# A change to a kernel

A Trainium2 kernel in raw Bass. Each change is traced through the code before it is run; then its result is given, and at the end why.

## The inputs

From the reference program:

~~~python
D_MODEL = 2048
BATCH = 1
SEQ = 256
DEPTH = 1
CHUNK = 64
N_MIXERS = 3
HEAD_DIM = 64
ROPE_THETA = 10000.0
MAX_START_FRAME = 4096
RMS_EPS = 1e-6
SUBLN_EPS = 1e-5
MASK_VALUE = -1e30
SWA_WINDOW = 128
SWA_WINDOW_CHUNKS = SWA_WINDOW // CHUNK
SWA_Q_HEADS = D_MODEL // HEAD_DIM
SWA_KV_HEADS = 8
SWA_GROUP = SWA_Q_HEADS // SWA_KV_HEADS
DIFF_HEADS = D_MODEL // (2 * HEAD_DIM)
DIFF_Q_BLOCK = 128
RWKV_HEAD = 64
RWKV_HEADS = D_MODEL // RWKV_HEAD
RWKV_DECAY_LORA = 96
RWKV_AAA_LORA = 96
RWKV_GATE_LORA = 256
RWKV_LNX_EPS = 64e-5
FFN_HIDDEN = ((8 * D_MODEL // 3 + 255) // 256) * 256
N_SWA_LAYERS = (DEPTH + N_MIXERS - 1) // N_MIXERS
N_DIFF_LAYERS = (DEPTH + N_MIXERS - 2) // N_MIXERS
N_RWKV_LAYERS = DEPTH // N_MIXERS
kernel_name = "hybrid_swa_diff_rwkv7_adaln_sandwich"
~~~

The reference program's inputs, by name, type and shape:

~~~text
x: float32 [1, 256, 2048]
c: float32 [1, 2048]
positions: int32 [1, 256]
mod_w: float32 [1, 2048, 12288]
mod_b: float32 [1, 12288]
norm_g: float32 [1, 4, 2048]
ffn_w_in: float32 [1, 2048, 11264]
ffn_w_out: float32 [1, 5632, 2048]
swa_w_qkv: float32 [1, 2048, 3072]
swa_w_o: float32 [1, 2048, 2048]
swa_sinks: float32 [1, 32]
diff_w_qkv: float32 [0, 2048, 6144]
diff_w_o: float32 [0, 2048, 2048]
diff_lambda: float32 [0, 4, 64]
diff_subln_g: float32 [0, 128]
rwkv_mu: float32 [0, 6, 2048]
rwkv_w_rkv: float32 [0, 3, 2048, 2048]
rwkv_w_o: float32 [0, 2048, 2048]
rwkv_w0: float32 [0, 2048]
rwkv_w1: float32 [0, 2048, 96]
rwkv_w2: float32 [0, 96, 2048]
rwkv_a0: float32 [0, 2048]
rwkv_a1: float32 [0, 2048, 96]
rwkv_a2: float32 [0, 96, 2048]
rwkv_g1: float32 [0, 2048, 256]
rwkv_g2: float32 [0, 256, 2048]
rwkv_k_k: float32 [0, 2048]
rwkv_k_a: float32 [0, 2048]
rwkv_r_k: float32 [0, 32, 64]
rwkv_lnx_g: float32 [0, 2048]
rwkv_lnx_b: float32 [0, 2048]
~~~

## The kernel

This version passes the check below. Parts that the changes do not touch are left out, as marked.

~~~python
from contextlib import ExitStack
import concourse.bass as bass
from concourse import mybir
P = 128
F32 = mybir.dt.float32
F32R = mybir.dt.float32r
I32 = mybir.dt.int32
ACT = mybir.ActivationFunctionType
ALU = mybir.AluOpType
AX = mybir.AxisListType
D = 2048
T = 256
HB = T // P
KT = D // P
N = 512
NB = D // N
# ... lines 17 to 26 left out
RMS_EPS = 1e-6
# ... lines 28 to 31 left out
MP = 2
# ... lines 33 to 40 left out
def after(q, s, n=1):
    return q + (s + n) // 4, (s + n) % 4
def build(nc, x, cT, pos, invf, mod_w, modbT, gT, w_qkv, w_o, sinks, w_in, w_out, out):
    with ExitStack() as ctx:
        def sb(name, shape, dt=F32):
            return ctx.enter_context(nc.sbuf_tensor(name, shape, dt))
        def sem(name):
            return ctx.enter_context(nc.semaphore(name))
# ... lines 49 to 53 left out
        hThi = sb("hThi", [P, KT, T], F32R)
        hTlo = sb("hTlo", [P, KT, T], F32R)
# ... lines 56 to 60 left out
        modT = sb("modT", [P, 6 * KT])
        acol = sb("acol", [P, KT])
# ... lines 63 to 68 left out
        ssq = sb("ssq", [P, HB, NB])
        stat = sb("stat", [P, 16])
        rstd = sb("rstd", [P, 8])
# ... lines 72 to 79 left out
        ctx.enter_context(nc.sbuf_tensor("arena", [P, 80 * 256], F32))
# ... lines 81 to 87 left out
        oThi = at("oThi", 0, [P, KT, T], F32R)
        oTlo = at("oTlo", 16, [P, KT, T], F32R)
# ... lines 90 to 100 left out
        x1 = at("x1", 48, [P, HB, D])
        grow = at("grow", 64, [P, D])
        diag1 = at("diag1", 72, [P, 8, P])
        junk = at("junk", 76, [P, N])
        hf = at("hf", 76, [P, 2, 4 * P])
# ... lines 106 to 109 left out
        ps = ctx.enter_context(nc.psum_tensor("ps", [P, 8, N], F32))
        w_loaded = [sem(f"w_loaded{s}") for s in range(WRING)]
        hi_done, lo_done, lop_done = sem("hi_done"), sem("lo_done"), sem("lop_done")
        pe_done = sem("pe_done")
        m_loaded = [sem(f"m_loaded{s}") for s in range(MRING)]
        acc_step = sem("acc_step")
        joined, reduced, mod_added = sem("joined"), sem("reduced"), sem("mod_added")
        c_in, k_in, x_in, x1_in = sem("c_in"), sem("k_in"), sem("x_in"), sem("x1_in")
        consts = sem("consts")
        id_zero, id_done = sem("id_zero"), sem("id_done")
        silu_c = sem("silu_c")
        setup = sem("setup")
        sines = sem("sines")
        tables = sem("tables")
        xsq, xms, xrs, xn, xt, nT_done = (sem(n) for n in ("xsq", "xms", "xrs", "xn", "xt", "nT_done"))
        a1, hf_done, hhi_done, h_ready = (sem(n) for n in ("a1", "hf_done", "hhi_done", "h_ready"))
        half_done, half_evac = sem("half_done"), sem("half_evac")
        rope_a, rope_b, rope_c = sem("rope_a"), sem("rope_b"), sem("rope_c")
        zeros, k_staged, v_staged = sem("zeros"), sem("k_staged"), sem("v_staged")
        qk_pe, qT_done, kT_done = sem("qk_pe"), sem("qT_done"), sem("kT_done")
        sc_pe, sc_read, rmax, m_ready, es_sum, es_done = (
            sem(n) for n in ("sc_pe", "sc_read", "rmax", "m_ready", "es_sum", "es_done"))
        p_exp, den_sum, r_ready, p_act, p_pool = (
            sem(n) for n in ("p_exp", "den_sum", "r_ready", "p_act", "p_pool"))
# ... lines 134 to 142 stand in the diff
        y2_half, y2sq, y2ms, y2rs, y2_step, stored = (
            sem(n) for n in ("y2_half", "y2sq", "y2ms", "y2rs", "y2_step", "stored"))
        MCOL0, MCOL, MCOL2 = 6, 5, 7
        block = ctx.enter_context(nc.Block())
        @block.sync
        def _(sp):
            def load_w(q, s, src, first=False):
                if not first:
                    for done in (hi_done, lo_done, lop_done):
                        sp.wait_ge(done, 4 * q + s - 3)
                sp.dma_start(raw[:, s], src).then_inc(w_loaded[s], 16)
            def load_m(n, j, col=None, first=False):
                if not first:
                    sp.wait_ge(acc_step, MP * (MPN * n + j - 3))
                c = n if col is None else col
                src = mod_w.rearrange("(j t p) n -> j p t n", p=P, t=MP)[j][:, :, bass.ds(c * N, N)]
                sp.dma_start(mraw[:, j % 4], src).then_inc(m_loaded[j % 4], 16)
            def block_src(w, r, col):
                return w.rearrange("(r t p) n -> r p t n", p=P, t=WP)[r][:, :, bass.ds(col, N)]
            sp.dma_start(ccol[:, :], cT).then_inc(c_in, 16)
            def load_first_w(g):
                load_w(g // 4, g % 4, block_src(w_qkv, g // 3, (D, D + KVW, 0)[g % 3]), first=g < 4)
# ... lines 165 to 206 left out
            for b in range(HB):
                sp.dma_start(x1[:, b], x[b * P:(b + 1) * P, :]).then_inc(x1_in, 16)
# ... lines 209 to 225 left out
            with sp.Fori(0, FT // 4) as i:
                for s in range(4):
                    src = w_out.rearrange("(k s p) (a n) -> s p k a n", p=P, s=4, n=N)[s][:, bass.ds(i, 1)]
                    load_w(G_F2 // 4 + i, s, src)
            for b in range(HB):
                for e in range(2):
                    sp.wait_ge(y2_step, 6 * b + 4 + e + 1)
                    cs = slice(e * D // 2, (e + 1) * D // 2)
# ... lines 234 to 236 left out
        def _(act):
            A = nc.scalar.activation
            def hi(q, s):
                act.wait_ge(w_loaded[s], 16 * (q + 1))
                if not (isinstance(q, int) and 4 * q + s < SRING):
                    act.wait_ge(pe_done, 4 * q + s - 1)
                A(whi[:, s % 2], raw[:, s], ACT.Copy).then_inc(hi_done, 1)
# ... lines 244 to 250 left out
            for b in range(HB):
                A(nT[:, 8 * b:8 * b + 8].rearrange("p k t -> p (k t)"), x0[:, b], ACT.Square,
                  accum_out=ssq[:, b, 0:1]).then_inc(xsq, 1)
# ... lines 254 to 264 left out
            def half_ready(sig, count, q, b):
                if b == 0:
                    act.wait_ge(sig, count)
                else:
                    act.wait_ge(pe_done, 4 * q + 4)
            for c in range(4):
                act.wait_ge(hf_done, c + 1)
                A(hThi[:, 4 * c:4 * c + 4], nT[:, 4 * c:4 * c + 4], ACT.Copy).then_inc(hhi_done, 1)
                for g in range(3 * c, 3 * c + 3):
                    hi(g // 4, g % 4)
            for e, dst in enumerate((qs, vr, qs)):
                for b in range(HB):
                    act.wait_ge(half_done if b == 0 else pe_done, e + 1 if b == 0 else 10 + e)
                    if e == 2 and b == 0:
                        act.wait_ge(rope_c, 1)
                    A(dst[:, b], ps[:, 2 * e + b], ACT.Copy).then_inc(half_evac, 1)
                if e == 0:
                    hi(3, 0)
            def probs(i, u, between=None):
                act.wait_ge(m_ready, 2 * i + u + 1)
                for b in range(HB):
                    for h in range(4):
                        s = s0[:, u, h] if b == 0 else s1[:, u, h, CHUNK:]
                        p = A(s, s, ACT.Exp, bias=negm[:, u, b, h:h + 1], scale=SCALE,
                              accum_out=den[:, u, b, h:h + 1])
# ... lines 290 to 293 left out
                A(esink[:, u], esink[:, u], ACT.Exp).then_inc(es_done, 1)
# ... lines 295 to 300 left out
            def pT_out(i):
                for u in range(2):
                    for part in range(3):
                        act.wait_ge(pt_pe, 6 * i + 3 * u + part + 1)
                        A(pT[:, u, part].rearrange("p h t -> p (h t)"), ps[:, 3 + 2 * u + part if part else 2 + u],
                          ACT.Copy).then_inc(pt_act, 1)
            def oT_out(i):
                for u in range(2):
                    act.wait_ge(pv_pe, 2 * i + u + 1)
                    A(oThi[:, bass.ds(4 * i + 2 * u, 2)].rearrange("p a t -> p (a t)"), ps[:, 6 + u],
                      ACT.Copy).then_inc(oThi_done, 1)
            def attention(i, first, last):
# ... lines 313 to 317 left out
                if not first:
                    act.wait_ge(rope_c, i + 2)
                    pT_out(i - 1)
                hi(*after(q, 2))
                for e in range(2):
                    act.wait_ge(qk_pe, 3 * i + e + 1)
                    A(qT[:, 2 * e:2 * e + 2].rearrange("p a t -> p (a t)"), ps[:, 2 + e],
                      ACT.Copy).then_inc(qT_done, 1)
                act.wait_ge(qk_pe, 3 * i + 3)
                A(kT[:].rearrange("p u t -> p (u t)"), ps[:, 4], ACT.Copy).then_inc(kT_done, 1)
                if not first:
                    oT_out(i - 1)
                hi(*after(q, 3))
                probs(i, 0)
                if last:
                    probs(i, 1)
                    return
                def evac_q(b):
                    half_ready(half_done, i + 4, q, b)
                    A(qs[:, b], ps[:, b], ACT.Copy).then_inc(half_evac, 1)
                act.wait_ge(rope_c, i + 2)
                evac_q(0)
                probs(i, 1, between=lambda: evac_q(1))
# ... lines 341 to 350 stand in the diff
            attention(3, False, True)
            normalise(3)
            pT_out(3)
            oT_out(3)
            evac_y(0)
            def grow_evac(rnd, b0, n0):
                for e in range(2):
                    act.wait_ge(diag_pe, n0 + 2 * rnd + e + 1)
                    A(grow[:, (2 * rnd + e) * N:(2 * rnd + e + 1) * N], ps[:, b0 + e],
                      ACT.Copy).then_inc(grow_done, 1)
            with act.Fori(1, 3) as w:
# ... lines 362 to 391 stand in the diff
                              ps[:, 6].rearrange("p (k t) -> p k t", t=P), ACT.Copy).then_inc(guT_done, 1)
                        if u == 0 and s == 3:
                            if not first:
                                act.wait_ge(gu_done, 2 * i)
                            for b in range(HB):
                                half_ready(f_half, 2 * i + 1, q, b)
                                A(sg[:, b], ps[:, b], ACT.Silu).then_inc(silu_done, 1)
                        if tail and u == 1 and s in (0, 2):
                            grow_evac(s // 2, 4, 4)
            def gk(i, s):
                act.wait_ge(pe_done, G_F2 + 4 * i + s - 3)
                if isinstance(i, int) and i == 0 and s == 0:
                    act.wait_ge(guT_done, 2 * (FB - 1))
                A(hThi[:, s], guT[:, bass.ds(4 * i + s, 1)].rearrange("p k t -> p (k t)"),
                  ACT.Copy).then_inc(gk_hi, 1)
            f1(0, True, False)
            with act.Fori(1, FB - 1) as i:
                f1(i, False, False)
            f1(FB - 1, False, True)
            act.wait_ge(gu_pe, 2 * FB - 1)
            A(guT[:, 4 * FB - 4:4 * FB, 0:P], ps[:, 6].rearrange("p (k t) -> p k t", t=P),
              ACT.Copy).then_inc(guT_done, 1)
# ... lines 414 to 427 left out
            for b in range(HB):
                act.wait_ge(y2_half, b + 1)
                A(guT[:, 8 * b:8 * b + 8].rearrange("p k t -> p (k t)"),
                  ps[:, 4 * b:4 * b + 4].rearrange("p a n -> p (a n)"), ACT.Square,
                  accum_out=stat[:, 2 + b:3 + b]).then_inc(y2sq, 1)
        @block.vector
        def _(dve):
            V = nc.vector
            def lo(q, s):
                dve.wait_ge(hi_done, 4 * q + s + 1)
                V.tensor_tensor(wlo[:, s % 2, 0:2], raw[:, s, 0:2], whi[:, s % 2, 0:2].bitcast(F32),
                                ALU.subtract).then_inc(lo_done, 1)
            def mod(n, j, a, waits):
# ... lines 441 to 443 left out
                for t in range(MP):
                    k = MP * j + t
                    c = ccol[:, k:k + 1]
                    if k < 2:
                        ins = V.tensor_scalar(acc[:, a, t], mraw[:, j % 4, t], c, None, ALU.mult)
                    else:
                        dve.wait_ge(acc_step, KT * n + k - 1)
                        ins = V.scalar_tensor_tensor(acc[:, a, t], mraw[:, j % 4, t], c, acc[:, a, t],
                                                     ALU.mult, ALU.add)
                    ins.then_inc(acc_step, 1)
            def mod_add(n, bank=MCOL):
                dve.wait_ge(reduced, n + 1)
                V.tensor_tensor(modT[:, bass.ds(4 * n, 4)], ps[:, bank, 0:4], mbias[:, bass.ds(4 * n, 4)],
                                ALU.add).then_inc(mod_added, 1)
            count = [0]
            def link(ins):
                count[0] += 1
                ins.then_inc(setup, 1)
                dve.wait_ge(setup, count[0])
# ... lines 463 to 491 left out
            def modulate(c):
# ... lines 493 to 502 left out
                for k in range(4 * c, 4 * c + 4):
                    ins = V.tensor_scalar(nT[:, k], nT[:, k], acol[:, k:k + 1], modT[:, k:k + 1],
# ... lines 505 to 554 left out
            def max_and_sinks(i):
                def second(u):
                    V.tensor_tensor(s1[:, u, :, CHUNK:].rearrange("p (e m) k -> p e m k", e=2),
                                    ps[:, 4 + 2 * u:6 + 2 * u, 0:6 * CHUNK].rearrange("p e (m k) -> p e m k", m=2),
                                    mask[:].unsqueeze(1).unsqueeze(1).broadcast_to([P, 2, 2, 3 * CHUNK]),
                                    ALU.add).then_inc(sc_read, 1)
                def first_half(u):
                    V.tensor_tensor(s0[:, u].rearrange("p (e m) k -> p e m k", e=2),
                                    ps[:, 2:4, u * 256:(u + 1) * 256].rearrange("p e (m k) -> p e m k", m=2),
                                    mask[:, CHUNK:].unsqueeze(1).unsqueeze(1).broadcast_to([P, 2, 2, P]),
                                    ALU.add).then_inc(sc_read, 1)
# ... lines 566 to 571 left out
                for u in range(2):
                    dve.wait_ge(sc_read, 4 * i + 2 * u + 2)
                    V.tensor_reduce(mx[:, u, 0], s0[:, u], AX.X, ALU.max).then_inc(rmax, 1)
                    V.tensor_reduce(mx[:, u, 1], s1[:, u, :, CHUNK:], AX.X, ALU.max).then_inc(rmax, 1)
# ... lines 576 to 581 left out
                    V.tensor_tensor(esink[:, u].rearrange("p b h -> p (b h)"),
                                    negm[:, u].rearrange("p b h -> p (b h)"),
                                    sinkp[:, bass.ds(16 * i + 8 * u, 8)], ALU.add).then_inc(es_sum, 1)
            def denominator(i, u):
                dve.wait_ge(p_exp, 2 * i + u + 1)
                dve.wait_ge(es_done, 2 * i + u + 1)
                V.tensor_tensor(den[:, u], den[:, u], esink[:, u], ALU.add).then_inc(den_sum, 1)
                dve.wait_ge(den_sum, 2 * i + u + 1)
                V.reciprocal(den[:, u], den[:, u]).then_inc(r_ready, 1)
            def oT_lo(i):
                for u in range(2):
                    dve.wait_ge(oThi_done, 2 * i + u + 1)
                    V.tensor_tensor(oTlo[:, bass.ds(4 * i + 2 * u, 2)].rearrange("p a t -> p (a t)"), ps[:, 6 + u],
                                    oThi[:, bass.ds(4 * i + 2 * u, 2)].rearrange("p a t -> p (a t)").bitcast(F32),
                                    ALU.subtract).then_inc(oT_ready, 1)
            def attention(i, first, last):
                q = 3 + i
                m1, m2 = 9 + 2 * i, 10 + 2 * i
                def m(which, *js):
                    for j in js:
                        n = m1 - 1 + which
                        mod(n, j, which % 2, n - 1)
                turned = rope_parts(1 + i, 2 * (3 + i), qr[:])
                next(turned)
# ... lines 606 to 618 stand in the diff
                m(2, 0)
                if not first:
                    oT_lo(i - 1)
                mod_add(m1)
                m(2, 1, 2, 3)
                max_and_sinks(i)
                lo(*after(q, 3))
                m(2, 4)
                denominator(i, 0)
                m(2, 5)
                if last:
# ... lines 630 to 638 left out
            mod_add(16)
            for j in range(4, 8):
                mod(17, j, 1, 16)
            V.tensor_tensor(vcol[:, :], modT[:, 2 * KT:3 * KT], gcol[:, 1], ALU.mult).then_inc(vc, 1)
            with dve.Fori(1, 3) as w:
                for s, js in enumerate(((0, 1), (2, 3, 4), (5, 6, 7), ())):
                    lo(*after(6 + w, s))
                    if s == 0:
                        mod_add(16 + w)
                    for j in js:
                        mod(17 + w, j, 0, 17 + w)
            mod_add(19)
# ... lines 651 to 705 stand in the diff
                                          ps[:, 7].rearrange("p (k t) -> p k t", t=P)).then_inc(guT_done, 1)
                        if with_mod:
                            for j in F_MOD[4 * u + s]:
                                mod(GT_F - 1 + i, j, 0, GT_F - 1 + i)
                if with_mod:
                    mod_add(GT_F - 1 + i)
                for b in range(HB):
                    if b == 0:
                        dve.wait_ge(f_half, 2 * i + 2)
                    else:
                        dve.wait_ge(pe_done, 4 * (q + 1) + 4)
                    dve.wait_ge(silu_done, 2 * i + b + 1)
                    V.tensor_tensor(gu[:, b], sg[:, b], ps[:, 2 + b], ALU.mult).then_inc(gu_done, 1)
            def gk_low(i, s):
                dve.wait_ge(gk_hi, 4 * i + s + 1)
                V.tensor_tensor(hTlo[:, s], guT[:, bass.ds(4 * i + s, 1)].rearrange("p k t -> p (k t)"),
                                hThi[:, s].bitcast(F32), ALU.subtract).then_inc(gk_lo, 1)
            f1(0, True, False, False)
            with dve.Fori(1, 5) as i:
                f1(i, False, True, False)
            dve.wait_ge(mod_added, 24)
            dve.wait_ge(diag_done, 2)
            V.tensor_tensor(vcol[:, :], modT[:, 5 * KT:6 * KT], gcol[:, 3], ALU.mult).then_inc(vc, 1)
# ... lines 729 to 732 left out
            V.tensor_copy(guT[:, 4 * FB - 4:4 * FB, P:2 * P],
                          ps[:, 7].rearrange("p (k t) -> p k t", t=P)).then_inc(guT_done, 1)
# ... lines 735 to 747 left out
            for b in range(HB):
                dve.wait_ge(y2sq, b + 1)
                V.tensor_scalar(stat[:, 10 + b:11 + b], stat[:, 2 + b:3 + b], 1.0 / D, RMS_EPS, ALU.mult,
                                ALU.add).then_inc(y2ms, 1)
                dve.wait_ge(y2rs, b + 1)
                for e in range(4):
                    cs = slice(e * N, (e + 1) * N)
                    V.scalar_tensor_tensor(guT[:, 16 + 2 * e:18 + 2 * e].rearrange("p k t -> p (k t)"),
                                           ps[:, 4 * b + e], rstd[:, 4 + b:5 + b], grow[:, cs], ALU.mult,
                                           ALU.mult).then_inc(y2_step, 1)
                for e in range(2):
                    cs = slice(e * D // 2, (e + 1) * D // 2)
                    dve.wait_ge(y2_step, 6 * b + 2 * e + 2)
                    V.tensor_tensor(x1[:, b, cs], x1[:, b, cs],
                                    guT[:, 16 + 4 * e:20 + 4 * e].rearrange("p k t -> p (k t)"),
                                    ALU.add).then_inc(y2_step, 1)
        @block.gpsimd
        def _(pool):
            G = nc.gpsimd
            def lo(q, s):
                pool.wait_ge(hi_done, 4 * q + s + 1)
                G.tensor_tensor(wlo[:, s % 2, 2:4], raw[:, s, 2:4], whi[:, s % 2, 2:4].bitcast(F32),
                                ALU.subtract).then_inc(lop_done, 1)
            def inv_root(dst, src, done):
                G.tensor_tensor(dst, src, mhalf[:, :], ALU.pow).then_inc(done, 1)
            G.memset(ident[:, :], 0.0).then_inc(id_zero, 1)
# ... lines 774 to 780 left out
            def join(n, a):
                pool.wait_ge(acc_step, KT * (n + 1))
                G.tensor_tensor(acc[:, a, 0], acc[:, a, 0], acc[:, a, 1], ALU.add).then_inc(joined, 1)
            def rope(n, half_count):
                pool.wait_ge(half_evac, half_count)
                x4 = qs[:].rearrange("p b (h d) -> p b h d", d=HD)
                t4 = rtmp[:].rearrange("p b (h d) -> p b h d", d=HD)
                for a, b in ((0, HALF), (HALF, 0)):
                    G.tensor_tensor(t4[:, :, :, a:a + HALF], x4[:, :, :, b:b + HALF],
                                    ropeS[:, :, a:a + HALF].unsqueeze(2).broadcast_to([P, HB, 8, HALF]),
                                    ALU.mult).then_inc(rope_b, 1)
# ... lines 792 to 805 left out
            def normalise(i, u):
                pool.wait_ge(r_ready, 2 * i + u + 1)
                G.tensor_tensor(s0[:, u], s0[:, u], den[:, u, 0].unsqueeze(2).broadcast_to([P, 4, P]),
                                ALU.mult).then_inc(p_pool, 1)
                if u == 0:
                    p = s1[:, u, :, CHUNK:]
                    G.tensor_tensor(p, p, den[:, u, 1].unsqueeze(2).broadcast_to([P, 4, 3 * CHUNK]),
                                    ALU.mult).then_inc(p_pool, 1)
            def attention(i, first, last):
# ... lines 815 to 829 left out
                if first:
                    pool.wait_ge(half_evac, 4)
# ... lines 832 to 835 left out
                lo(*after(q, 3))
                normalise(i, 0)
                if last:
# ... lines 839 to 845 left out
            def diagonals(dst, rnd):
                for k in range(8):
                    ins = G.tensor_scalar(dst[:, k], ident[:, :], vcol[:, 8 * rnd + k:8 * rnd + k + 1], None,
                                          ALU.mult)
                ins.then_inc(diag_done, 1)
            with pool.Fori(1, 3) as w:
                for s in range(4):
                    lo(*after(6 + w, s))
                    if s == 2:
                        join(17 + w, 0)
            pool.wait_ge(vc, 1)
            diagonals(diag1, 0)
            for s in range(2):
# ... lines 859 to 882 stand in the diff
            diagonals(diag3, 0)
            for s in range(2):
                lo(*after(11 + 2 * (FB - 1), s))
            pool.wait_ge(diag_pe, 6)
            diagonals(diag3, 1)
            for s in range(2, 4):
                lo(*after(11 + 2 * (FB - 1), s))
            q2 = G_F2 // 4
            with pool.Fori(0, FT // 4 - 1) as i:
                for s in range(4):
                    lo(*after(q2 + i, s))
            for s in range(3):
                lo(*after(q2 + FT // 4 - 1, s))
            for b in range(HB):
                pool.wait_ge(y2ms, b + 1)
                inv_root(rstd[:, 4 + b:5 + b], stat[:, 10 + b:11 + b], y2rs)
        @block.tensor
        def _(pe):
# ... lines 901 to 908 left out
            def project(q, s, hT, lT, bank, half_sig, bank_free=None, slot=None, halves=(0, 1)):
                r = s if slot is None else slot
                split_ready(q, r)
                for b in halves:
                    if s == 0 and bank_free is not None:
                        pe.wait_ge(bank_free[0], bank_free[1] + b)
                    for t in range(WP):
                        k = WP * s + t
                        last = three(ps[:, bank + b], hT[:, k, b * P:(b + 1) * P], lT[:, k, b * P:(b + 1) * P],
                                     r, t, k == 0, k == KT - 1)
                    if s == 3 and b == 0:
                        last.then_inc(half_sig, 1)
                if 1 in halves:
                    last.then_inc(pe_done, 1)
            def turn(dst, src):
                return nc.tensor.transpose(dst, src, ident[:, :])
            def reduce(n, a, bank=MCOL, col=0):
# ... lines 926 to 928 left out
                for f in range(4):
                    last = mm(ps[:, bank, col + f:col + f + 1], acc[:, a, 0, f * P:(f + 1) * P], ones[:, 0:1],
                              start=True, stop=True)
                last.then_inc(reduced, 1)
            pe.wait_ge(id_done, 1)
            pe.wait_ge(consts, 1)
            for b in range(HB):
                pe.wait_ge(xn, b + 1)
                for r in range(4):
                    for t in range(4):
                        last = turn(ps[:, 4 * b + r, t * P:(t + 1) * P], x0[:, b, (4 * r + t) * P:(4 * r + t + 1) * P])
                    last.then_inc(xt, 1)
# ... lines 941 to 977 left out
            def attention(i, first, last):
# ... lines 979 to 1026 left out
                if last:
# ... lines 1028 to 1035 left out
            attention(3, False, True)
            reduce(17, 1)
            def spread(src, rnd, bank, n0):
                pe.wait_ge(diag_done, n0 // 2 + rnd + 1)
                for e in range(2):
                    for k in range(4):
                        t = mm(ps[:, bank + e, k * P:(k + 1) * P], ones[:, :], src[:, 4 * e + k],
                               start=True, stop=True)
                    t.then_inc(diag_pe, 1)
            with pe.Fori(1, 3) as w:
# ... lines 1046 to 1070 stand in the diff
                    for t in range(4):
                        last = turn(ps[:, 6 + b, t * P:(t + 1) * P], gu[:, b, t * P:(t + 1) * P])
# ... lines 1073 to 1085 stand in the diff
                        reduce(GT_F - 1 + i, 0)
                    if tail and s == 0:
                        spread(diag3, 0, 4, 4)
                    if tail and s == 2:
                        pe.wait_ge(grow_done, 6)
                        spread(diag3, 1, 4, 4)
            f1(0, True, False, False)
            with pe.Fori(1, 5) as i:
                f1(i, False, True, False)
            with pe.Fori(5, FB - 1) as i:
                f1(i, False, False, False)
            f1(FB - 1, False, False, True)
            gu_turn(FB)
            def f2(i, first, end):
                for s in range(4):
# ... lines 1101 to 1103 left out
                    for b in range(HB):
                        tok = slice(b * P, (b + 1) * P)
                        for n in range(NB):
                            if first and s == 0 and b == 0 and n == 0:
                                pe.wait_ge(silu_done, 2 * FB)
                            if first and s == 0 and b == 0 and n == 2:
                                pe.wait_ge(gu_done, 2 * FB)
                            if first and s == 0 and b == 1 and n == 0:
                                pe.wait_ge(grow_done, 8)
                            if first and s == 0 and b == 1 and n == 2:
                                pe.wait_ge(guT_done, 2 * FB)
                            last = three(ps[:, 4 * b + n], hThi[:, s, tok], hTlo[:, s, tok], s, n,
                                         first and s == 0, end and s == 3)
                        if end and s == 3:
                            last.then_inc(y2_half, 1)
                    if not (end and s == 3):
                        last.then_inc(pe_done, 1)
            f2(0, True, False)
            with pe.Fori(1, FT // 4 - 1) as i:
                f2(i, False, False)
# ... lines 1124 to 1130 stand in the diff
    from concourse import mybir as mb
    from concourse.bass_utils import run_bass_kernel_spmd as run
    def cols(a):
        return np.ascontiguousarray(a.reshape(-1, P).T)
    x = np.ascontiguousarray(inputs["x"])[0]
    gains = np.stack([cols(inputs["norm_g"][0, n]) for n in range(4)], axis=1)
    power = np.arange(0, HD, 2, dtype=np.float32) / np.float32(HD)
    invf = (np.float32(1.0) / np.power(np.float32(10000.0), power)).astype(np.float32)
    sinks = np.asarray(inputs["swa_sinks"])[0].reshape(4, 2, 2, 2).transpose(0, 1, 3, 2)
    sinks = np.repeat(sinks[:, :, None], HB, axis=2).reshape(1, 2 * QH)
    arrays = {
        "x": x,
        "cT": cols(inputs["c"][0]),
        "pos": np.ascontiguousarray(np.asarray(inputs["positions"])[0].reshape(HB, P).T),
        "invf": np.ascontiguousarray(np.broadcast_to(invf, (P, HALF))),
        "mod_w": np.ascontiguousarray(inputs["mod_w"][0]),
        "modbT": cols(inputs["mod_b"][0]),
# ... lines 1148 to 1150 left out
        "sinks": np.ascontiguousarray(np.broadcast_to(sinks, (P, 2 * QH))),
# ... lines 1152 to 1163 left out
~~~

## The check

Each version is built for the chip and then run in the instruction-level simulator with its race detector on. The run must end, and the outputs must be finite and agree with the reference within bounds. A version can fail by a data race, a semaphore race, a deadlock, NaN or inf, wrong values, a read of memory that it has not written, or a refusal by the build. The simulator fills memory that was never written with NaN and refuses most reads of bytes that still belong to an earlier tile.

## Change 1, to the kernel above

~~~diff
--- before.py
+++ after.py
@@ -134,9 +134,9 @@
         pt_pe, pt_act = sem("pt_pe"), sem("pt_act")
         pv_pe, oThi_done, oT_ready = sem("pv_pe"), sem("oThi_done"), sem("oT_ready")
         vc, diag_done, diag_pe, grow_done = sem("vc"), sem("diag_done"), sem("diag_pe"), sem("grow_done")
-        ysq, ychain, yms, yrs = sem("ysq"), sem("ychain"), sem("yms"), sem("yrs")
-        x1_done, x1sq, n2_done, n2_pe = sem("x1_done"), sem("x1sq"), sem("n2_done"), sem("n2_pe")
-        hf2, hhi2, h2_ready, a2 = sem("hf2"), sem("hhi2"), sem("h2_ready"), sem("a2")
+        ysq, ychain, yms, yrs, z_done = sem("ysq"), sem("ychain"), sem("yms"), sem("yrs"), sem("z_done")
+        x1_done, x1sq, n2_act, n2_dve, n2_pe = (sem(n) for n in ("x1_done", "x1sq", "n2_act", "n2_dve", "n2_pe"))
+        hf2, hhi2, h2_ready, h2p_ready, a2 = (sem(n) for n in ("hf2", "hhi2", "h2_ready", "h2p_ready", "a2"))
         f_half, silu_done, gu_done, gu_pe, guT_done = (
             sem(n) for n in ("f_half", "silu_done", "gu_done", "gu_pe", "guT_done"))
         gk_hi, gk_lo = sem("gk_hi"), sem("gk_lo")
@@ -341,10 +341,12 @@
             def evac_y(w):
                 for b in range(HB):
                     half_ready(half_done, 7 + w, 6 + w, b)
+                    yb = y[:, b, bass.ds(w * N, N)]
+                    A(yb, ps[:, b], ACT.Copy).then_inc(half_evac, 1)
+                    act.wait_ge(half_evac, 12 + 2 * w + b + 1)
                     if not (isinstance(w, int) and w == b == 0):
                         act.wait_ge(ysq, 2 * w + b)
-                    A(junk[:, :], ps[:, b], ACT.Square, accum_out=ssq[:, b, bass.ds(w, 1)]).then_inc(ysq, 1)
-                    A(y[:, b, bass.ds(w * N, N)], ps[:, b], ACT.Copy).then_inc(half_evac, 1)
+                    A(junk[:, :], yb, ACT.Square, accum_out=ssq[:, b, bass.ds(w, 1)]).then_inc(ysq, 1)
             attention(0, True, False)
             with act.Fori(1, 3) as i:
                 attention(i, False, False)
@@ -362,30 +364,44 @@
                 for s in range(4):
                     hi(*after(6 + w, s))
                 evac_y(w)
-            for s in range(4):
-                hi(*after(9, s))
-                if s == 0:
-                    grow_evac(0, 2, 0)
-                if s == 2:
-                    grow_evac(1, 2, 0)
-            evac_y(3)
-            for b in range(HB):
-                act.wait_ge(x1_done, b + 1)
-                A(y[:, b], x1[:, b], ACT.Square, accum_out=stat[:, b:b + 1]).then_inc(x1sq, 1)
-                act.wait_ge(yrs, 2 * b + 2)
-                A(y[:, b], x1[:, b], ACT.Copy, scale=rstd[:, 2 + b:3 + b]).then_inc(n2_done, 1)
-            for b in range(HB):
-                for r in range(4):
-                    act.wait_ge(hf2, 4 * b + r + 1)
+            hi(9, 1)
+            grow_evac(0, 2, 0)
+            hi(9, 2)
+            grow_evac(1, 2, 0)
+            hi(9, 3)
+            def squares_y3(b):
+                half_ready(half_done, 10, 9, b)
+                act.wait_ge(ysq, 6 + b)
+                A(junk[:, :], ps[:, b], ACT.Square, accum_out=ssq[:, b, 3:4]).then_inc(ysq, 1)
+            def squares_x1(b):
+                for e in range(4):
+                    cs = slice(e * N, (e + 1) * N)
+                    act.wait_ge(x1_done, 4 * b + e + 1)
+                    A(y[:, b, cs], x1[:, b, cs], ACT.Square, accum_out=ssq[:, b, e:e + 1]).then_inc(x1sq, 1)
+            def h2_hi(*steps):
+                for n in steps:
+                    b, r = H2_STEPS[n]
+                    act.wait_ge(hf2, n + 1)
                     A(hThi[:, 4 * r:4 * r + 4, b * P:(b + 1) * P],
-                      hf[:, r % 2].rearrange("p (k t) -> p k t", t=P), ACT.Copy).then_inc(hhi2, 1)
+                      hf[:, n % 2].rearrange("p (k t) -> p k t", t=P), ACT.Copy).then_inc(hhi2, 1)
+            squares_y3(0)
+            squares_x1(0)
+            hi(10, 0)
+            squares_y3(1)
+            hi(10, 1)
+            h2_hi(0, 1)
+            squares_x1(1)
+            act.wait_ge(yrs, 4)
+            A(y[:, 1, 0:D // 2], x1[:, 1, 0:D // 2], ACT.Copy, scale=rstd[:, 3:4]).then_inc(n2_act, 1)
+            h2_hi(2, 3, 4, 5, 6, 7)
             def f1(i, first, tail):
                 q = 10 + 2 * i
                 for u in range(2):
                     for s in range(4):
                         if tail and u == 1 and s == 3:
                             gk(0, 0)
-                        hi(*after(q + u, s))
+                        if not (first and u == s == 0):
+                            hi(*after(q + u, s))
                         if u == 0 and s == 1 and not first:
                             act.wait_ge(gu_pe, 2 * i - 1)
                             A(guT[:, bass.ds(4 * i - 4, 4), 0:P],
@@ -606,13 +622,9 @@
                 if not first:
                     denominator(i - 1, 1)
                 lo(*after(q, 0))
-                if first:
-                    mod_add(8, MCOL0)
+                mod_add(8 + 2 * i, MCOL0 if first else MCOL2)
                 next(turned)
-                m(1, 0, 1)
-                if not first:
-                    mod_add(8 + 2 * i, MCOL2)
-                m(1, 2, 3, 4)
+                m(1, 0, 1, 2, 3, 4)
                 lo(*after(q, 1))
                 m(1, 5, 6, 7)
                 lo(*after(q, 2))
@@ -651,55 +663,96 @@
             dve.wait_ge(mod_added, 20)
             V.scalar_tensor_tensor(acol[:, :], modT[:, 4 * KT:5 * KT], 1.0, gcol[:, 2], ALU.add,
                                    ALU.mult).then_inc(a2, 1)
-            for s in range(4):
-                lo(*after(9, s))
-            dve.wait_ge(grow_done, 4)
-            dve.wait_ge(x1_in, 32)
-            for b in range(HB):
+            def gate(cols, count):
+                dve.wait_ge(grow_done, count)
+                V.tensor_tensor(y[:, :, cols], y[:, :, cols],
+                                grow[:, cols].unsqueeze(1).broadcast_to([P, HB, cols.stop - cols.start]),
+                                ALU.mult).then_inc(z_done, 1)
+            def z_last(b):
                 dve.wait_ge(ysq, 7 + b)
-                V.tensor_reduce(stat[:, 4 + b:5 + b], ssq[:, b], AX.X, ALU.add).then_inc(ychain, 1)
-                dve.wait_ge(ychain, 2 * b + 1)
-                V.tensor_scalar(stat[:, 6 + b:7 + b], stat[:, 4 + b:5 + b], 1.0 / D, RMS_EPS, ALU.mult,
+                V.tensor_tensor(y[:, b, 3 * N:], ps[:, b], grow[:, 3 * N:], ALU.mult).then_inc(z_done, 1)
+            def norm_y(b):
+                dve.wait_ge(ysq, 7 + b)
+                V.tensor_scalar(stat[:, 6 + b:7 + b], ssq[:, b, 3:4], 1.0 / D, stat[:, 4 + b:5 + b], ALU.mult,
                                 ALU.add).then_inc(yms, 1)
-                dve.wait_ge(half_evac, 19 + b)
+            def residual(b):
+                dve.wait_ge(z_done, 3 + b)
                 dve.wait_ge(yrs, 2 * b + 1)
-                V.scalar_tensor_tensor(y[:, b], y[:, b], rstd[:, b:b + 1], grow[:, :], ALU.mult,
-                                       ALU.mult).then_inc(ychain, 1)
-                dve.wait_ge(ychain, 2 * b + 2)
-                V.tensor_tensor(x1[:, b], x1[:, b], y[:, b], ALU.add).then_inc(x1_done, 1)
-                dve.wait_ge(x1sq, b + 1)
+                for e in range(4):
+                    cs = slice(e * N, (e + 1) * N)
+                    V.scalar_tensor_tensor(x1[:, b, cs], y[:, b, cs], rstd[:, b:b + 1], x1[:, b, cs], ALU.mult,
+                                           ALU.add).then_inc(x1_done, 1)
+                dve.wait_ge(x1sq, 4 * b + 4)
+                V.tensor_reduce(stat[:, b:b + 1], ssq[:, b], AX.X, ALU.add).then_inc(ychain, 1)
+                dve.wait_ge(ychain, 3 + b)
                 V.tensor_scalar(stat[:, 8 + b:9 + b], stat[:, b:b + 1], 1.0 / D, RMS_EPS, ALU.mult,
                                 ALU.add).then_inc(yms, 1)
-            dve.wait_ge(a2, 1)
-            def h2_mod(b, r):
-                dve.wait_ge(n2_pe, 4 * b + r + 1)
-                if 4 * b + r >= 2:
-                    dve.wait_ge(h2_ready, 4 * b + r - 1)
-                bank = H2_BANKS[4 * b + r]
-                for t in range(4):
-                    k = 4 * r + t
-                    ins = V.tensor_scalar(hf[:, r % 2, t * P:(t + 1) * P], ps[:, bank, t * P:(t + 1) * P],
-                                          acol[:, k:k + 1], modT[:, 3 * KT + k:3 * KT + k + 1], ALU.mult, ALU.add)
-                ins.then_inc(hf2, 1)
-            def h2_lo(b, r):
-                dve.wait_ge(hhi2, 4 * b + r + 1)
+            def norm_x1(b, e):
+                dve.wait_ge(yrs, 2 * b + 2)
+                cs = slice(e * D // 2, (e + 1) * D // 2)
+                V.tensor_scalar(y[:, b, cs], x1[:, b, cs], rstd[:, 2 + b:3 + b], None, ALU.mult).then_inc(n2_dve, 1)
+            def h2_mod(*steps):
+                for n in steps:
+                    b, r = H2_STEPS[n]
+                    dve.wait_ge(n2_pe, 4 * b + r + 1)
+                    if n >= 2:
+                        dve.wait_ge(h2p_ready if n % 2 else h2_ready, n // 2)
+                    for t in range(4):
+                        k = 4 * r + t
+                        ins = V.tensor_scalar(hf[:, n % 2, t * P:(t + 1) * P],
+                                              ps[:, H2_BANKS[4 * b + r], t * P:(t + 1) * P],
+                                              acol[:, k:k + 1], modT[:, 3 * KT + k:3 * KT + k + 1],
+                                              ALU.mult, ALU.add)
+                    ins.then_inc(hf2, 1)
+            def h2_lo(n):
+                b, r = H2_STEPS[n]
+                dve.wait_ge(hhi2, n + 1)
                 V.tensor_tensor(hTlo[:, 4 * r:4 * r + 4, b * P:(b + 1) * P],
-                                hf[:, r % 2].rearrange("p (k t) -> p k t", t=P),
+                                hf[:, n % 2].rearrange("p (k t) -> p k t", t=P),
                                 hThi[:, 4 * r:4 * r + 4, b * P:(b + 1) * P].bitcast(F32),
                                 ALU.subtract).then_inc(h2_ready, 1)
-            steps = [(b, r) for b in range(HB) for r in range(4)]
-            h2_mod(*steps[0])
-            for n in range(1, 8):
-                h2_mod(*steps[n])
-                h2_lo(*steps[n - 1])
-            h2_lo(*steps[7])
+            lo(9, 1)
+            dve.wait_ge(half_evac, 16)
+            dve.wait_ge(ysq, 4)
+            gate(slice(0, 2 * N), 2)
+            lo(9, 2)
+            dve.wait_ge(ysq, 6)
+            gate(slice(2 * N, 3 * N), 4)
+            V.tensor_reduce(stat[:, 12:14], ssq[:, :, 0:3], AX.X, ALU.add).then_inc(ychain, 1)
+            dve.wait_ge(ychain, 1)
+            V.tensor_scalar(stat[:, 4:6], stat[:, 12:14], 1.0 / D, RMS_EPS, ALU.mult, ALU.add).then_inc(ychain, 1)
+            dve.wait_ge(ychain, 2)
+            lo(9, 3)
+            dve.wait_ge(x1_in, 32)
+            dve.wait_ge(a2, 1)
+            norm_y(0)
+            z_last(0)
+            residual(0)
+            norm_x1(0, 0)
+            norm_x1(0, 1)
+            lo(10, 0)
+            norm_y(1)
+            z_last(1)
+            h2_mod(0)
+            h2_mod(1)
+            h2_lo(0)
+            lo(10, 1)
+            residual(1)
+            norm_x1(1, 1)
+            h2_mod(2, 3)
+            h2_lo(2)
+            h2_mod(4, 5)
+            h2_lo(4)
+            h2_mod(6, 7)
+            h2_lo(6)
             def f1(i, first, with_mod, tail):
                 q = 10 + 2 * i
                 for u in range(2):
                     for s in range(4):
                         if tail and u == 1 and s == 3:
                             gk_low(0, 0)
-                        lo(*after(q + u, s))
+                        if not (first and u == s == 0):
+                            lo(*after(q + u, s))
                         if u == 0 and s == 1 and not first:
                             dve.wait_ge(gu_pe, 2 * i)
                             V.tensor_copy(guT[:, bass.ds(4 * i - 4, 4), P:2 * P],
@@ -859,24 +912,39 @@
                 lo(*after(9, s))
             pool.wait_ge(diag_pe, 2)
             diagonals(diag1, 1)
-            for s in range(2, 4):
-                lo(*after(9, s))
-            for b in range(HB):
-                pool.wait_ge(yms, 2 * b + 1)
-                inv_root(rstd[:, b:b + 1], stat[:, 6 + b:7 + b], yrs)
-                pool.wait_ge(yms, 2 * b + 2)
-                inv_root(rstd[:, 2 + b:3 + b], stat[:, 8 + b:9 + b], yrs)
-            def f1(i, with_mod):
+            lo(9, 3)
+            def rstds(n):
+                pool.wait_ge(yms, n + 1)
+                dst, src = n % 2 * 2 + n // 2, 6 + n % 2 * 2 + n // 2
+                inv_root(rstd[:, dst:dst + 1], stat[:, src:src + 1], yrs)
+            def h2_lo(n):
+                b, r = H2_STEPS[n]
+                pool.wait_ge(hhi2, n + 1)
+                G.tensor_tensor(hTlo[:, 4 * r:4 * r + 4, b * P:(b + 1) * P],
+                                hf[:, n % 2].rearrange("p (k t) -> p k t", t=P),
+                                hThi[:, 4 * r:4 * r + 4, b * P:(b + 1) * P].bitcast(F32),
+                                ALU.subtract).then_inc(h2p_ready, 1)
+            rstds(0)
+            rstds(1)
+            lo(10, 0)
+            rstds(2)
+            lo(10, 1)
+            h2_lo(1)
+            rstds(3)
+            for n in (3, 5, 7):
+                h2_lo(n)
+            def f1(i, first, with_mod):
                 for u in range(2):
                     for s in range(4):
-                        lo(*after(10 + 2 * i + u, s))
+                        if not (first and u == s == 0):
+                            lo(*after(10 + 2 * i + u, s))
                         if with_mod and (u, s) == (1, 1):
                             join(GT_F - 1 + i, 0)
-            f1(0, False)
+            f1(0, True, False)
             with pool.Fori(1, 5) as i:
-                f1(i, True)
+                f1(i, False, True)
             with pool.Fori(5, FB - 1) as i:
-                f1(i, False)
+                f1(i, False, False)
             for s in range(4):
                 lo(*after(10 + 2 * (FB - 1), s))
             pool.wait_ge(vc, 2)
@@ -1046,25 +1114,36 @@
                 for s in range(4):
                     project(6 + w, s, oThi, oTlo, 0, half_done, (half_evac, 2 * (6 + w) - 1))
                 reduce(17 + w, 0)
-            for s in range(4):
-                project(9, s, oThi, oTlo, 0, half_done, (half_evac, 17))
-                if s == 0:
-                    spread(diag1, 0, 2, 0)
-                if s == 2:
-                    pe.wait_ge(grow_done, 2)
-                    spread(diag1, 1, 2, 0)
+            def project9(s, halves=(0, 1)):
+                project(9, s, oThi, oTlo, 0, half_done, (half_evac, 17), halves=halves)
+            project9(0)
+            spread(diag1, 0, 2, 0)
+            project9(1)
+            pe.wait_ge(grow_done, 2)
+            spread(diag1, 1, 2, 0)
             for b in range(HB):
-                pe.wait_ge(n2_done, b + 1)
+                for s in (2, 3):
+                    project9(s, (b,))
+            def norm_turn(b):
                 for r in range(4):
-                    n = 4 * b + r
-                    if n >= 4 and H2_BANKS[n] in H2_BANKS[:n]:
-                        pe.wait_ge(hf2, H2_BANKS.index(H2_BANKS[n]) + 1)
-                    if n == 0:
+                    if b == 0:
+                        pe.wait_ge(n2_dve, r // 2 + 1)
+                    elif r // 2:
+                        pe.wait_ge(n2_dve, 3)
+                    else:
+                        pe.wait_ge(n2_act, 1)
+                    bank = H2_BANKS[4 * b + r]
+                    if bank == 2:
                         pe.wait_ge(grow_done, 4)
+                    if b == 1 and bank in H2_BANKS[0:4]:
+                        pe.wait_ge(hf2, H2_STEPS.index((0, H2_BANKS.index(bank))) + 1)
+                    if b == 0 and bank == MCOL:
                         pe.wait_ge(mod_added, 20)
                     for t in range(4):
-                        last = turn(ps[:, H2_BANKS[n], t * P:(t + 1) * P], y[:, b, (4 * r + t) * P:(4 * r + t + 1) * P])
+                        k = 4 * r + t
+                        last = turn(ps[:, bank, t * P:(t + 1) * P], y[:, b, k * P:(k + 1) * P])
                     last.then_inc(n2_pe, 1)
+            norm_turn(0)
             def gu_turn(i):
                 for b in range(HB):
                     pe.wait_ge(gu_done, 2 * (i - 1) + b + 1)
@@ -1073,13 +1152,20 @@
                     last.then_inc(gu_pe, 1)
             def f1(i, first, with_mod, tail):
                 q = 10 + 2 * i
-                for s in range(4):
-                    if first:
-                        pe.wait_ge(h2_ready, 4 + s + 1)
-                    free = (half_evac, 19) if first else (silu_done, 2 * i - 1)
-                    project(q, s, hThi, hTlo, 0, f_half, free)
-                    if s == 1 and not first:
-                        gu_turn(i)
+                if first:
+                    for pair in ((0, 1), (2, 3)):
+                        for b in range(HB):
+                            if b == 1 and pair == (0, 1):
+                                norm_turn(1)
+                            for s in pair:
+                                n = H2_STEPS.index((b, s))
+                                pe.wait_ge(h2p_ready if n % 2 else h2_ready, n // 2 + 1)
+                                project(q, s, hThi, hTlo, 0, f_half, halves=(b,))
+                else:
+                    for s in range(4):
+                        project(q, s, hThi, hTlo, 0, f_half, (silu_done, 2 * i - 1))
+                        if s == 1:
+                            gu_turn(i)
                 for s in range(4):
                     project(q + 1, s, hThi, hTlo, 2, f_half, None if first else (gu_done, 2 * i - 1))
                     if with_mod and s == 2:
@@ -1124,7 +1210,8 @@
             f2(FT // 4 - 1, False, True)
 SETUP_ANGLES = 17
 F_MOD = [(0, 1), (2,), (3,), (4, 5), (6,), (7,), (), ()]
-H2_BANKS = [2, 3, 4, 5, 6, 7, 2, 3]
+H2_STEPS = [(0, 0), (0, 1), (1, 0), (1, 1), (0, 2), (0, 3), (1, 2), (1, 3)]
+H2_BANKS = [4, 5, 6, 7, 2, 3, 4, 5]
 def kernel(**inputs):
     import numpy as np
     import concourse.bacc as bacc
~~~

### Trace

1. The diff in order.
   - Semaphores: `n2_done` is split into `n2_act` and `n2_dve`; `z_done` and `h2p_ready` are added.
   - ACT `evac_y`: copies PSUM to `y` first, then squares from `y`.
   - ACT tail: `hi(9,1)`..`hi(10,1)`, `grow_evac`, `squares_y3`, `squares_x1`, `h2_hi`; banks 0-3, `junk`, `ssq`, `hf`, `hThi`.
   - DVE attention: `mod_add(8+2i)` moves ahead of `next(turned)`.
   - DVE tail: `gate`, `z_last`, `norm_y`, `residual`, `norm_x1`, `h2_mod`, `h2_lo`; `stat` 0-1, 4-9 and 12-13.
   - Pool: `rstds` and odd-numbered `h2_lo`.
   - PE: project 9 and the first `f1` are split by token half; `norm_turn`.
   - Tables: `H2_STEPS` and a new `H2_BANKS`.

2. `evac_y` counts. `half_evac` is 6 after the three setup projections and gains 2 in each of attention 0, 1, 2, giving 12. For w=0 the copies make 13 and 14, and the wait `12 + 2 * w + b + 1` asks for 13 and 14. For w=2 it asks for 17 and 18. The PE asks for `2*(6+w)-1+b`, which is 13/14 for w=1, and project 9 asks for 17/18. `junk` keeps its `ysq` wait. The same-engine read of `y` is fenced by the added wait.

3. Is a weight step lost or doubled? `after(9,s)` gives (9,1), (9,2), (9,3), (10,0). ACT and DVE now name these and also (10,1). Pool keeps its two-step loop and adds (9,3), (10,0), (10,1). Each `f1(0)` skips u=s=0, which is exactly (10,1). Every step is produced once on each engine.

4. Project 9 on the PE. s=0 and s=1 run both halves, then b=0 runs s=2,3 and b=1 runs s=2,3. `pe_done` rises only for b=1: 37, 38, then 39 and 40. `hi(9,3)` needs 38 and `hi(10,0)` needs 39, so `whi` slot 0 is not overwritten before the b=1 use of s=2. Banks 0 and 1 are separate zero regions, and k==0 starts each once. `half_done` reaches 10 once.

5. Bank 0 and 1 readers. ACT `squares_y3(b)` reads bank b, and `z_last(b)` waits for `ysq` 7+b, so ACT and DVE do not meet in a bank. The new first `f1` passes no `bank_free`. Is bank 0 free? The PE waits for `h2_ready` 1, made after `residual(0)` waited for `z_done` 3. For bank 1, `norm_turn(1)` waits for `n2_dve` 3, made after `residual(1)` waited for `z_done` 4. Both banks are covered.

6. `gate`. The first takes columns 0:1024 with `half_evac` 16, `ysq` 4 and `grow_done` 2. The second takes 1024:1536 with `ysq` 6 and `grow_done` 4. ACT's squares read ungated `y`, and the `ysq` waits place those reads first. `z_last` fills 1536:2048 from PSUM before any reader, with one PSUM input.

7. Statistics. `stat[:,12:14]` sums three blocks (`ychain` 1), and `stat[:,4:6]` adds eps (`ychain` 2). `norm_y` adds ssq3/D with one immediate and one pointer scalar. `ssq[:,b,3]` is overwritten by `squares_x1` only after `x1_done`, which needs `yrs`, hence `norm_y` complete. `yms` runs y0, x0, y1, x1; `rstds` 0..3 reads 6, 8, 7, 9 and writes 0, 2, 1, 3. `residual` waits for `yrs` 1/3 and `norm_x1` for 2/4. `ychain` 3 and 4 match `3+b`.

8. `y` reuse. ACT squares into `y[:,b,cs]` after the residual of that chunk has read it. DVE rewrites `y` after `x1sq` 4b+4. For b=1, ACT writes columns 0:1024 and DVE 1024:2048 after `yrs` 4. The PE waits for `n2_act` 1 and `n2_dve` 3 respectively.

9. `H2_BANKS`. Token half 0 uses 4, 5, 6, 7; half 1 uses 2, 3, 4, 5. Bank 5 has the `mod_added` 20 wait and bank 2 the `grow_done` 4 wait. Reused bank 4 waits for `hf2` 1, bank 5 for `hf2` 2, matching steps 0 and 1. The second `f1` projection writes banks 2 and 3 after `h2p_ready` 4, which follows `hf2` 8.

10. `hf` slots. `h2_mod(2)` waits for `h2_ready` 1, (3) for `h2p_ready` 1, (6) for `h2_ready` 3, (7) for `h2p_ready` 3. Each low part waited for `hhi2` n+1, so ACT's read is done as well. `junk` shares offset 76 with `hf[:,0]`: its last write is `squares_y3(1)`, and `z_last(1)` waits for `ysq` 8 before `h2_mod(0)`. The Trainium skill page on VectorE warns that its DRAIN alone does not secure a same-engine read; here the DVE low part is ordered through `hhi2`.

11. Can the queues lock? ACT's `h2_hi(0,1)` needs `h2_mod(0)` and `h2_mod(1)`, which need only `norm_turn(0)` and `norm_x1(0)`. DVE `lo(10,1)` needs `hi(10,1)`, already ahead on ACT with `pe_done` 40. Pool `h2_lo(1)` lets the PE pass (0,1), then `norm_turn(1)` needs `rstds(3)`, next on Pool. `residual(1)` needs `squares_x1(1)`, after `h2_hi(0,1)`. Steps 2..7 need no `hi(10,2)`. No cycle appears.

12. First `f1`. `pe_done` 41, 42 come from b=1 of s=0,1; `hi(10,3)` needs 42. `sg[:,0]` may now be written before the PE reaches the last b=1 step. Does `sg` share bytes with `hf`? Its address is left out. Before that write ACT waits in `hi(11,0)` for `pe_done` 43, behind `h2_ready` 4, the last use of `hf` slot 0. `sg[:,1]` waits for `pe_done` 44, behind `h2p_ready` 4. An overlap starting at 76 is therefore safe too.

13. The moved `mod_add(8+2i)`. It needs `reduced` 9+2i. The products of group 8+2i come from the previous attention's `m(2, ...)`, so neither `m(1,0,1)` nor this trip's acc slot 1 feeds it. Could the PE put that reduce behind the transposes of `qr`, or behind `pT_out(i-1)`, which waits for `rope_c` i+2? Then DVE would wait ahead of its own `next(turned)`. The PE and Pool lines there are left out. The first trip already had this order, and the printed lines show no such cycle for later trips.

14. Operands. Pool's new instructions touch SBUF only; DVE's two-input operations start in partition 0. No illegal form shows.

15. Forecast: the printed counts, banks and buffer reuse close. The riskiest new accesses are the unguarded bank 0/1 restarts, closed by `pe.wait_ge(h2p_ready if n % 2 else h2_ready, n // 2 + 1)` and `norm_turn(1)`. The residual risk is a deadlock at the moved `mod_add`, which rests on lines left out. A pass is expected.

Verdict before the run: it passes the check (chance of passing: 77 in 100).

### Result

The version passed the check.

## Why change 1 passed

A near version failed with a data race:

~~~text
PsumBankConflict: PSUM bank conflict (core 0): Activation READ(ps) and the earlier DVE READ(ps) both use PSUM bank 0, partitions 0-31, and nothing orders them: the earlier instruction is DVE instruction #516 and engine Activation is only synchronized with DVE instructions through #515.
Prior Instruction I-3207 : DVE TensorTensor wait:S[half_done]>=10 out=[dt.float32@y_66_set+1536:[[4096, 128], [1, 512]]] in=[dt.float32@ps_set:[[4096, 128], [1, 512]], dt.float32@grow_68_set+1536:[[2048, 128], [1, 512]]] op=AluOpType.mult  update:S[z_done]++1
[cut]
~~~

From that version to this one:

~~~diff
--- before.py
+++ after.py
@@ -670,8 +670,5 @@
                                 ALU.mult).then_inc(z_done, 1)
             def z_last(b):
-                if b == 0:
-                    dve.wait_ge(half_done, 10)
-                else:
-                    dve.wait_ge(pe_done, 40)
+                dve.wait_ge(ysq, 7 + b)
                 V.tensor_tensor(y[:, b, 3 * N:], ps[:, b], grow[:, 3 * N:], ALU.mult).then_inc(z_done, 1)
             def norm_y(b):
@@ -729,12 +726,12 @@
             dve.wait_ge(x1_in, 32)
             dve.wait_ge(a2, 1)
+            norm_y(0)
             z_last(0)
-            norm_y(0)
             residual(0)
             norm_x1(0, 0)
             norm_x1(0, 1)
             lo(10, 0)
+            norm_y(1)
             z_last(1)
-            norm_y(1)
             h2_mod(0)
             h2_mod(1)
~~~

The tightest place is PSUM bank 0 or 1 after projection 9, where two engines read the same sums. ACT's `squares_y3(b)` reads `ps[:, b]` and ends with `.then_inc(ysq, 1)`. DVE's `z_last(b)` reads `ps[:, b]` too, after `dve.wait_ge(ysq, 7 + b)`. Six `ysq` increments come from `evac_y(0)` to `evac_y(2)`, so `squares_y3(0)` makes 7 and `squares_y3(1)` makes 8; each DVE read starts after the ACT read of its bank. `norm_y(b)`, now called first, carries the same wait, so either line alone orders the pair.

The near version let `z_last(0)` start on `half_done` 10, the event that also releases `squares_y3(0)`, and called `norm_y(0)` afterwards. The message prints the DVE read, I-3207, with `wait:S[half_done]>=10`, and an Activation read of bank 0 that nothing orders with it. The Activation instruction is cut; it is likely the square in `squares_y3(0)`. Bank 1 had the same exposure through `pe_done` 40, not run.

The deciding rule, two engines in one PSUM bank and quadrant must be ordered even if both only read, stands in the message and in the Trainium skill's PSUM page, which measured such ScalarE and VectorE reads colliding on trn2.

The trace in hindsight. The forecast was right. Step 5 decided it: "`z_last(b)` waits for `ysq` 7+b, so ACT and DVE do not meet in a bank" is the order that the near version lacked. Step 15 ranked the bank 0/1 restarts as riskier; those hold as well.

Step 11 is false in "which need only `norm_turn(0)` and `norm_x1(0)`": on the DVE queue `h2_mod(0)` also stands behind `lo(10, 0)` (`hi_done` 41) and behind `norm_y(1)` and `z_last(1)` (`ysq` 8). ACT issues `hi(10, 0)` and `squares_y3(1)` before `h2_hi(0, 1)`, so there is no cycle.

Step 12 left the unprinted address of `sg` open and argued from printed waits that an overlap with `hf` would be safe; step 13 rested on left-out PE and Pool lines. The pass bears out step 13 for the simulator; for step 12 it shows only that no conflict arose at the real address of `sg`.

To carry over. When a change makes two engines read the same PSUM bank and quadrant, check that one read is ordered after the other, for example by a wait for a semaphore raised by the other's read or by a chain of waits that starts from it; sharing the producer's signal does not order them.
